# A change to a kernel

A Trainium2 kernel in raw Bass. Each change is traced through the code before it is run; then its result is given, and at the end why.

## The inputs

From the reference program:

~~~python
D_MODEL = 1024
BATCH = 1
SEQ = 256
DEPTH = 2
CHUNK = 64
Q_BLOCK = 128
N_GROUPS = 4
GROUP_WIDTH = D_MODEL // N_GROUPS
D_MIX = N_GROUPS * GROUP_WIDTH
HEAD_DIM = 64
N_HEADS_G = GROUP_WIDTH // HEAD_DIM
DIFF_D = HEAD_DIM // 2
Q_LORA = 256
KV_LORA = 128
QK_NOPE = 64
QK_ROPE = 32
V_HEAD = HEAD_DIM
ROPE_THETA = 10000.0
IDX_HEADS = 8
IDX_DIM = 32
TOPK_MAX = 256
BAND_CHUNKS = 8
REL_CLIP = 128
D_FF = 2816
N_EXPERTS = 8
TOP_K = 2
D_FF_EXPERT = 3584
N_DENSE = (DEPTH + 1) // 2
N_MOE = DEPTH // 2
EPS = 1e-6
IN_LAYOUT = (
    ('a_q', N_HEADS_G * 2 * DIFF_D), ('a_k', N_HEADS_G * 2 * DIFF_D), ('a_v', N_HEADS_G * 2 * DIFF_D),
    ('b_qd', Q_LORA), ('b_kvd', KV_LORA), ('b_kr', QK_ROPE),
    ('c_q', GROUP_WIDTH), ('c_k', GROUP_WIDTH), ('c_v', GROUP_WIDTH),
    ('c_qi', IDX_HEADS * IDX_DIM), ('c_ki', IDX_DIM), ('c_wi', IDX_HEADS),
    ('d_q', GROUP_WIDTH), ('d_k', GROUP_WIDTH), ('d_v', GROUP_WIDTH),
)
DEPTH_2 = 1
N_HEADS_NA = 8
GRID_W = 64
def setup_inputs(seed=0):
    out = dict(first_inputs(seed))
    for name, value in second_inputs(seed + 1).items():
        if name != "x":
            out[name + "_2"] = value
    return out
def setup_inputs(seed=0):
    import zlib
    import numpy as np
    out = dict(_drawn_inputs(seed))
    spreads = {}
    factors = {'mla_q_norm_g': 8.0, 'band_rel_bias': 2.978, 'ffn2_post_g_2': 3.524}
    for name, (base, spread) in spreads.items():
        noise = np.random.default_rng([zlib.crc32(name.encode()), seed]).standard_normal(out[name].shape)
        drawn = base * np.exp(spread * noise) if base else spread * noise
        out[name] = jnp.asarray(drawn.astype(out[name].dtype))
    for name, factor in factors.items():
        out[name] = (out[name] * factor).astype(out[name].dtype)
    return out
~~~

## The kernel

This version passes the check below. Parts that the changes do not touch are left out, as marked.

~~~python
import math
from contextlib import ExitStack
import concourse.bass as bass
import numpy as np
from concourse import mybir
F32 = mybir.dt.float32
F32R = mybir.dt.float32r
BF16 = mybir.dt.bfloat16
I32 = mybir.dt.int32
ALU = mybir.AluOpType
ACT = mybir.ActivationFunctionType
AX_X = mybir.AxisListType.X
P = 128
T = 256
NB = T // P
D = 1024
# ... lines 17 to 22 left out
LAYERS = 2
# ... lines 24 to 46 left out
MOE_CHUNK = OUT1_CHUNK + 4
# ... lines 48 to 59 left out
ADA_CHUNKS = LAYERS * 6 * 4
ADA_EARLY = 8
ADA_MID = 26
ADA_IN_B = 5
COL = {}
_at = 0
for _name, _n in (("mix_g", 16), ("ffn_g", 16), ("f1_g", 8), ("mp_g", 8), ("f2_g", 8), ("out_g", 8), ("ada_b", 96),
                  ("q_g", 4), ("kv_g", 2), ("c", 8)):
    COL[_name] = _at
    _at += _n
N_COLS = _at
# ... lines 71 to 78 left out
        self.kind, self.half, self.layer, self.gi = kind, half, layer, gi
# ... lines 80 to 82 left out
        self.kind, self.b, self.part, self.g, self.layer, self.su = kind, b, part, g, g.layer, su
# ... lines 84 to 86 left out
def attention_plan():
    groups, units = [], []
    count = {"su": 0, "bi": 0, "pu": 0, "fill": 0, "idx": 0, "comb": 0}
    def take(name):
        count[name] += 1
        return count[name] - 1
    for layer in range(LAYERS + 1):
        kinds = "ABCD" if layer < LAYERS else ["N0", "N1", "L0", "L1"]
        first = len(groups)
        for kind in kinds:
            groups.append(Group(kind[0], int(kind[1]) if len(kind) > 1 else 0, layer, len(groups)))
        for g in groups[first:]:
            g.fill0 = count["fill"]
            g.n_fills = {"A": 2, "B": 10, "C": 4, "D": 2, "N": 2, "L": 2}[g.kind]
            count["fill"] += g.n_fills
        for g in groups[first:]:
# ... lines 103 to 117 left out
GROUPS, UNITS = attention_plan()
# ... lines 119 to 129 left out
def piece_no(chunk, half=0):
# ... lines 131 to 154 left out
def program(nc, d):
    with ExitStack() as ctx:
# ... lines 157 to 173 left out
        gate_mix = sb("gate_mix", [P, D])
        gate_ffn = sb("gate_ffn", [P, D])
        Z = sb("Z", [P, Z_WORDS])
# ... lines 177 to 181 left out
        ident, ones = unit[:, 0:P], unit[:, P:2 * P]
        cols = sb("cols", [P, N_COLS])
        cossin = sb("cossin", [P, NB, 2, 16])
        gdiff = sb("gdiff", [P, LAYERS, HD])
        modc = sb("modc", [P, 32])
# ... lines 187 to 198 left out
        ps = ctx.enter_context(nc.psum_tensor("ps", [P, 8, 512], F32))
# ... lines 200 to 213 left out
        ada_acc = Z[:, 0:6 * D].rearrange("p (m n) -> p m n", m=6)
# ... lines 215 to 259 left out
        ada_half, ada_used = sem("ada_half"), sem("ada_used")
# ... lines 261 to 265 left out
        mod_ps, mod_ready, mod_cols = sem("mod_ps"), sem("mod_ready"), sem("mod_cols")
        sq_ready, xn_ready, xt_ps, xt_ready = (sem(n) for n in ("sq_ready", "xn_ready", "xt_ps", "xt_ready"))
        gemm_out = sem("gemm_out")
# ... lines 269 to 277 left out
        dve_chain, root_in, root_out, half_ready = (sem(n) for n in ("dve_chain", "root_in", "root_out", "half_ready"))
        moe_sems = []
        for sweep, tag in enumerate(("", "_overflow")):
# ... lines 281 to 283 left out
            if sweep == 0:
                m.update(full=full, hi_ready=hi_ready, lo_ready=lo_ready, piece_done=piece_done,
                         first=piece_no(MOE_CHUNK), freed=piece_no(MOE_CHUNK))
            else:
                m.update(full=full_o, lo_ready=lo_ready_o, hi_ready=sem("hi_ready_overflow"),
                         piece_done=sem("piece_done_overflow"), first=0, freed=SPLITS)
# ... lines 290 to 300 left out
        def _(sp):
            sp.dma_start(X[:, :, :], d["x"].rearrange("a (b p) n -> p (a b) n", p=P)).then_inc(x_in, 16)
            def load_chunks(first, count):
# ... lines 304 to 307 left out
                stream_turns(sp, count, 1, first, load)
# ... lines 309 to 333 left out
        def _(pool):
            def load_ada(a, turn=0):
                before = a - ADA_RING if a >= ADA_EARLY + ADA_RING else a - ADA_EARLY
                pool.wait_ge(ada_used, turn * ADA_RING + (before + 1))
                src = ada[bass.ds(turn * ADA_RING + a, 1)].rearrange("a p n -> (a p) n")
                pool.dma_start(ada_ring[:, a % ADA_RING, :], src).then_inc(ada_full[a % ADA_RING], 16)
            def load_adas(first, count):
                with pool.Fori(0, count // ADA_RING) as turn:
                    for a in range(first, first + ADA_RING):
# ... lines 343 to 358 left out
            load_adas(ADA_EARLY, ADA_RING)
            root(0, 2)
            us = units_of(0)
            for n, u in enumerate(us):
                if n == 0:
                    root(0, 4)
                    for a in range(ADA_EARLY, ADA_EARLY + ADA_IN_B):
                        load_ada(a + ADA_RING)
                a = ADA_EARLY + ADA_IN_B + n
# ... lines 368 to 370 left out
                    root(4, 8)
            root(0, 2)
            load_adas(ADA_RING + ADA_MID, ADA_CHUNKS - ADA_RING - ADA_MID)
            root(0, 2)
            attention_roots()
            pool.wait_ge(mod_ready, 12)
            pool.dma_start(Z[:, TRI_AT:TRI_AT + 2 * P], d["tri_iota"]).then_inc(late_in, 16)
            pool.dma_start(Z[:, RW_AT:RW_AT + 64], d["router"]).then_inc(late_in, 16)
            pool.dma_start(Z[:, LNM_AT:LNM_AT + 512], d["lnm"]).then_inc(late_in, 16)
            pool.dma_start(Z[:, NA_AT:NA_AT + 4096], d["na"]).then_inc(late_in, 16)
            pool.dma_start(Z[:, DIL_AT:DIL_AT + 4096], d["dil"]).then_inc(late_in, 16)
            root(0, 2)
            pool.dma_start(final_g, d["rows"][4:5, :].broadcast_to([P, D])).then_inc(rows_in, 16)
            pool.dma_start(f1_post_g, d["rows"][5:6, :].broadcast_to([P, D])).then_inc(rows_in, 16)
            pool.wait_ge(x_ready, 8)
            pool.dma_start(gate_mix[:, :], d["rows"][6:7, :].broadcast_to([P, D])).then_inc(rows_in2, 16)
            pool.dma_start(gate_ffn[:, :], d["rows"][7:8, :].broadcast_to([P, D])).then_inc(rows_in2, 16)
            for lo, hi in ((4, 6), (0, 2), (4, 6), (0, 2), (0, 4), (4, 6), (0, 2), (4, 6)):
                root(lo, hi)
        @block.tensor
        def _(pe):
            def mark(s):
                nc.tensor.matmul(ps[0:1, 7, 0:2], zero[:, 0:1], finite[:, 0:2], start=True, stop=True,
                                 skip_group_check=True).then_inc(s, 1)
            def transpose_x(t):
                for j in range(4):
                    for kt in (2 * j, 2 * j + 1):
                        for b in range(NB):
                            m = nc.tensor.transpose(ps[:, j, (kt % 2) * T + b * P:(kt % 2) * T + (b + 1) * P],
                                                    XN[:, b, kt * P:(kt + 1) * P], ident[:, :])
                    m.then_inc(xt_ps, 1)
            def product(out, xh, xl, at, n, last):
                slot, c = at
                wh, wl = WH[:, slot, c:c + 512], WL[:, slot, c:c + 512]
                nc.tensor.matmul(out, xh, wh, start=n, stop=False, skip_group_check=True)
                nc.tensor.matmul(out, xh, wl, start=False, stop=False, skip_group_check=True)
                return nc.tensor.matmul(out, xl, wh, start=False, stop=last, skip_group_check=True)
            def up_piece(chunk, half, turn, banks, pair):
                pe.wait_ge(lo_ready, turn * (2 * RING) + (piece_no(chunk, half) + 1))
                for b in range(NB):
                    for i in range(2):
                        kt = 2 * pair + i
                        xs = slice(b * P, (b + 1) * P)
# ... lines 414 to 421 stand in the diff
                    for pair in range(4):
                        up_piece(GEMM_CHUNK[g] + 2 * q + pair // 2, pair % 2, 0, banks, pair)
            def clear_y(banks):
                for j in banks:
                    nc.tensor.matmul(ps[:, j, :], zero[:, :], finite, start=True, stop=False,
                                     skip_group_check=True)
            def ffn(i):
                n0 = FFN_CHUNK[i]
                h0 = FF_STEPS * i
                clear_y(range(4))
                def turn_both():
                    for b in range(NB):
                        for f in range(2):
                            m = nc.tensor.transpose(ps[:, 6 + b, f * P:(f + 1) * P], hbuf[:, b, f * P:(f + 1) * P], ident[:, :])
                    m.then_inc(hT_ps, 1)
                def down_piece(chunk, f, turn, last):
                    pe.wait_ge(lo_ready, turn * (2 * RING) + (piece_no(chunk, f) + 1))
                    for b in range(NB):
                        for half in range(2):
                            m = product(ps[:, 2 * b + half, :], hTH[:, b, f, :], hTL[:, b, f, :],
                                        (piece_no(chunk, f) % SPLITS, half * 512), False, last and f == 1)
                    m.then_inc(piece_done, 1)
                for pair in range(4):
                    up_piece(n0 + pair // 2, pair % 2, 0, (4, 5), pair)
                def step(n, turn, s):
                    k = turn * 2 + (h0 + 1 + s)
                    for pair in range(4):
                        if pair == 0:
                            pe.wait_ge(h_ready, k)
                        up_piece(n + pair // 2, pair % 2, turn, (4, 5), pair)
                        if pair == 0:
                            turn_both()
                    pe.wait_ge(hT_ready, k)
                    for f in range(2):
                        down_piece(n + 2, f, turn, False)
                stream_turns(pe, FF_STEPS - 1, 3, n0 + 2, step)
                pe.wait_ge(h_ready, h0 + FF_STEPS)
                turn_both()
# ... lines 460 to 479 stand in the diff
                f = g.fill0
                def wanted(i):
                    return first <= i < end
                def begin(f):
                    if f >= 1:
                        pe.wait_ge(filled, f)
                def tiles(srcs):
                    for i, src in enumerate(srcs):
                        for b in range(NB):
                            a = src(b)
                            m = nc.tensor.transpose(ps[0:a.shape[-1], 7, i * T + b * P:i * T + (b + 1) * P], a, ident[:, :])
                    return m
                def pair(col):
                    return [lambda b, c=c: PROJ[:, b, c:c + P] for c in (col, col + P)]
                if g.kind in "AD" or g.kind in "NL":
                    base = {"A": (A_Q, A_K), "D": (D_Q, D_K)}.get(g.kind)
                    if base is None:
                        h0 = (8 if g.kind == "L" else 0) + 4 * g.half
                        base = (h0 * HD, D + h0 * HD)
                    for c in base:
                        begin(f)
                        tiles(pair(c)).then_inc(fill_ps, 1)
                        f += 1
                if g.kind == "C":
                    for c in (C_Q, C_K, C_QI):
                        begin(f)
                        tiles(pair(c)).then_inc(fill_ps, 1)
                        f += 1
                    begin(f)
                    pe.wait_ge(c_ready, g.layer + 1)
                    tiles([lambda b: PROJ[:, b, C_KIREP:C_KIREP + P]]).then_inc(fill_ps, 1)
                if g.kind == "B":
                    if wanted(0):
                        begin(f)
                        pe.wait_ge(latent_in, 32 * (g.layer + 1))
                        pe.wait_ge(b_normed, g.layer + 1)
                        tiles(pair(B_QD)).then_inc(fill_ps, 1)
                    if wanted(1):
                        begin(f + 1)
                        tiles([lambda b: PROJ[:, b, B_KVD:B_KVD + P]]).then_inc(fill_ps, 1)
                    for b in range(NB):
                        if wanted(2 + b):
# ... lines 522 to 603 left out
            def route():
# ... lines 605 to 613 left out
                nc.tensor.matmul(ps[:, 7, 8:16], ones[:, :], r_sel[:, 0, :], start=False, stop=True)
                nc.tensor.matmul(ps[:, 7, 16:24], ones[:, :], r_sel[:, 0, :], start=True, stop=False)
                nc.tensor.matmul(ps[:, 7, 16:24], ones[:, :], r_sel[:, 1, :], start=False, stop=True).then_inc(rank_ps, 1)
            def experts(m):
                def piece(local, half, turn, e_pieces):
                    pe.wait_ge(m["lo_ready"], turn * (2 * RING) + e_pieces + (m["first"] + 2 * local + half + 1))
# ... lines 620 to 639 left out
                def gather(number):
                    pe.wait_ge(m["psel"], number)
# ... lines 642 to 646 left out
                def scatter(number):
                    pe.wait_ge(m["ye_ready"], number)
# ... lines 649 to 652 left out
                        mm.then_inc(m["sc_ps"], 1)
                clear_y(range(2))
                if m["sweep"] == 1:
                    for _ in range(SPLITS):
                        mark(m["piece_done"])
                gather(1)
                with pe.Fori(0, EXPERTS) as e:
                    turn_e = e * (EX_CHUNKS // RING)
                    e_pieces = e * (2 * EX_CHUNKS)
                    k_e = e * EX_STEPS
                    pe.wait_ge(m["xg_ready"], e + 1)
                    ups(0, 0, 0, e_pieces, range(4))
                    scatter(e + 1)
                    ups(2, 1, 0, e_pieces, range(1))
                    pe.wait_ge(m["h_ready"], k_e + 1)
                    turn_h(0)
                    ups(2, 1, 0, e_pieces, range(1, 4))
                    pe.wait_ge(m["sc_added"], e * 2 + 2)
                    clear_y(range(2))
                    pe.wait_ge(m["hT_ready"], k_e + 1)
                    downs(4, 0, 0, e_pieces, False)
                    with pe.Fori(0, (EX_STEPS - 2) // 2) as t:
                        for par in range(2):
                            local = 5 + 3 * par
                            k = t * 2 + k_e + (2 + par)
                            ups(local, par, t, e_pieces, range(1))
                            pe.wait_ge(m["h_ready"], k)
                            turn_h(1 - par)
                            ups(local, par, t, e_pieces, range(1, 4))
                            pe.wait_ge(m["hT_ready"], k)
                            downs(local + 2, 1 - par, t, e_pieces, False)
                    pe.wait_ge(m["h_ready"], k_e + EX_STEPS)
                    turn_h(1)
                    pe.wait_ge(m["wsel"], e + 1)
                    for b in range(NB):
                        mm = nc.tensor.transpose(ps[:, 6, b * P:(b + 1) * P], WSEL[:, b, :], ident[:, :])
                    mm.then_inc(m["ct_ps"], 1)
                    gather(e + 2)
                    pe.wait_ge(m["hT_ready"], k_e + EX_STEPS)
                    downs(EX_CHUNKS - 1, 1, 0, e_pieces, True)
                scatter(EXPERTS + 1)
                pe.wait_ge(m["sc_added"], 2 * EXPERTS + 2)
# ... lines 695 to 702 stand in the diff
                gemm(2 * layer)
                pe.wait_ge(gemm_out, 2 * sum(GEMM_GROUPS[:2 * layer + 1]))
# ... lines 705 to 718 stand in the diff
                    ffn(0)
                else:
                    route()
                    experts(moe_sems[0])
                    pe.wait_ge(route_ready, 1)
                    over = pe.value_load(flag[0:1, 0:1], min_val=0, max_val=1)
                    with pe.If(over > 0):
                        experts(moe_sems[1])
            pe.wait_ge(xn_ready, 10)
            transpose_x(6)
            pe.wait_ge(xt_ready, 28)
            ffn(1)
            pe.wait_ge(xn_ready, 12)
            transpose_x(7)
            pe.wait_ge(xt_ready, 32)
            gemm(4)
            attention(2)
            pe.wait_ge(xn_ready, 14)
            transpose_x(8)
            pe.wait_ge(xt_ready, 36)
            gemm(5)
            pe.wait_ge(xn_ready, 16)
            transpose_x(9)
            pe.wait_ge(xt_ready, 40)
            ffn(2)
        @block.scalar
        def _(act):
            def loads(pairs, s):
                for dst, src in pairs:
                    act.dma_start(dst, src).then_inc(s, 16)
            loads([(cols[:, :], d["cols"])], cols_in)
            loads([(unit[:, :], d["unit"])], cols_in)
            act.wait_ge(cols_in, 32)
            act.activation(csilu[:, :], cols[:, COL["c"]:COL["c"] + KT], ACT.Silu).then_inc(csilu_ready, 1)
            act.wait_ge(ada_ahead[3], 16)
            loads([(lam_in, d["lam"].broadcast_to([P, 256]).rearrange("p (l n) -> p l n", l=LAYERS)),
                   (gate_mix[:, :], d["rows"][0:1, :].broadcast_to([P, D])),
                   (gate_ffn[:, :], d["rows"][1:2, :].broadcast_to([P, D])),
                   (gdiff[:, :, :].rearrange("p l n -> p (l n)"), d["gdiff"].broadcast_to([P, LAYERS * HD])),
                   (cossin[:, :, :, :].rearrange("p b c n -> p (b c n)"), d["cossin"]),
                   (alibi[:, :], d["alibi"]), (cmask[:, :], d["cmask"]), (band[:, :], d["band"][0])], const_in)
            def squares(t):
# ... lines 761 to 764 left out
                if t == 8:
                    for b in range(NB):
                        for half in range(2):
                            cs = slice(half * 512, (half + 1) * 512)
                            act.activation(YB[:, b, cs], XN[:, b, cs], ACT.Square,
# ... lines 770 to 784 left out
            def ahead_hi(first):
                for half in range(SPLITS):
                    split_hi(first + half // 2, half % 2)
# ... lines 788 to 834 left out
            def result_squares(src, number, s, count):
                for b in range(NB):
                    act.wait_ge(s, count - 1 + b)
                    act.activation(XN[:, b, :], src[:, b, :], ACT.Square,
                                   accum_out=ss[:, 4 + b:5 + b]).then_inc(res_sq, 1)
            def copy_fills(g, first, end):
                qk = QK[:, g.gi % 2, :]
                f = g.fill0
                def fill(f, dst, src, scale=1.0, last=True):
                    if not first <= f - g.fill0 < end:
# ... lines 845 to 857 left out
                if g.kind == "B":
                    for i, (c, w) in enumerate(((B_QD, 256), (B_KVD, 128)) if first == 0 else ()):
# ... lines 860 to 864 left out
                    for kt in range(2):
                        at = COL["q_g"] + 2 * g.layer + kt
                        fill(f, qk[:, kt * T:(kt + 1) * T], ps[:, 7, kt * T:(kt + 1) * T], cols[:, at:at + 1], kt == 1)
                    at = COL["kv_g"] + g.layer
                    fill(f + 1, qk[:, 512:768], ps[:, 7, 0:T], cols[:, at:at + 1])
# ... lines 870 to 875 left out
            def probabilities(u):
                par = u.su % 2
                if u.su >= 2:
                    name, number = release(UNITS[u.su - 2])
                    act.wait_ge({"idx": idx_added, "comb": combined, "pT": pT_ps}[name], number)
# ... lines 881 to 886 left out
                for h in range(4):
                    s = head_slot(h)
                    ins = act.activation(PR[:, par, s, 0:u.nk], src[:, s, 0:u.nk], ACT.Exp, bias=nmax[:, par, s:s + 1],
# ... lines 890 to 907 left out
            def route():
                act.wait_ge(route_max, 1)
                for b in range(NB):
                    act.activation(r_exp[:, b, :], r_logit[:, b, 0:8], ACT.Exp, bias=r_nv1[:, b:b + 1])
                    ins = act.activation(r_e2[:, b:b + 1], r_top[:, b, 1:2], ACT.Exp, bias=r_nv1[:, b:b + 1])
                ins.then_inc(route_exp, 1)
            def experts(m):
# ... lines 915 to 927 left out
                def gathered(number):
                    act.wait_ge(m["xg_ps"], number)
                    for j in range(KT):
                        ins = act.activation(XG[:, j, :], ps[:, 2 + j // 4, (j % 4) * P:(j % 4 + 1) * P], ACT.Identity,
                                             scale=xscale[:, j:j + 1], bias=modc[:, 16 + j:17 + j])
                    ins.then_inc(m["xg_full"], 1)
                    act.wait_ge(m["xg_full"], number)
# ... lines 935 to 974 left out
            for layer in range(LAYERS):
# ... lines 976 to 978 left out
                if layer == 1:
                    loads([(gate_ffn[:, :], d["rows"][3:4, :].broadcast_to([P, D]))], gates_in)
                else:
                    act.wait_ge(ada_used, ADA_EARLY)
# ... lines 983 to 1000 left out
                if layer == 0:
                    loads([(gate_mix[:, :], d["rows"][2:3, :].broadcast_to([P, D]))], gates_in)
# ... lines 1003 to 1012 left out
            ahead_hi(FFN_CHUNK[1])
            squares(6)
            xt_split_hi(6)
            ffn(1)
            result_squares(YB, 1, y_out, 4)
            ahead_hi(GEMM_CHUNK[4])
            squares(7)
            xt_split_hi(7)
            gemm_copy(4)
            attention(2)
            squares(8)
            ahead_hi(GEMM_CHUNK[5])
            xt_split_hi(8)
            gemm_copy(5)
            result_squares(YB, 2, gemm_out, 2 * sum(GEMM_GROUPS))
            ahead_hi(FFN_CHUNK[2])
            squares(9)
            xt_split_hi(9)
            ffn(2)
            result_squares(YB, 3, y_out, 6)
        @block.vector
        def _(dve):
            linked = [0]
            def link(ins):
                linked[0] += 1
                ins.then_inc(dve_chain, 1)
                dve.wait_ge(dve_chain, linked[0])
            def ada_step(a, turn=0, m6=None):
                q = a % 4
                acc = ada_acc[:, (a % 24) // 4, :] if m6 is None else ada_acc[:, bass.ds(m6, 1), :].rearrange("p a n -> p (a n)")
                if m6 is None and ADA_RING <= a < ADA_EARLY:
                    dve.wait_ge(ada_ahead[a - ADA_RING], 16)
                    w = ada_places[a - ADA_RING]
                else:
                    loads = (a if a < ADA_RING else a - len(ADA_AHEAD)) // ADA_RING + 1
                    dve.wait_ge(ada_full[a % ADA_RING], turn * (16 * 4 // ADA_RING) + 16 * loads)
                    w = ada_ring[:, a % ADA_RING, :]
                if q == 0:
                    nc.vector.tensor_scalar(acc, w[:, 0:D], csilu[:, 0:1], None, ALU.mult).then_inc(ada_half, 1)
                else:
                    dve.wait_ge(ada_used, turn * 4 + a)
                    nc.vector.scalar_tensor_tensor(acc, w[:, 0:D], csilu[:, 2 * q:2 * q + 1], acc, ALU.mult,
                                                   ALU.add).then_inc(ada_half, 1)
# ... lines 1056 to 1081 stand in the diff
                    ins = nc.vector.tensor_scalar(out, sums, 1.0 / width, EPS, ALU.mult, ALU.add)
                roots[0] += 1
                ins.then_inc(root_in, 1)
                dve.wait_ge(root_out, roots[0])
            def normalise(t):
                dve.wait_ge(sq_ready, SQUARES[t])
                if t == 8:
                    inverse_root((rstd[:, 0:4], ss[:, 0:4], 512))
                    for b in range(NB):
                        for half in range(2):
                            cs = slice(half * 512, (half + 1) * 512)
                            ins = nc.vector.tensor_scalar(XN[:, b, cs], XN[:, b, cs],
                                                          rstd[:, 2 * b + half:2 * b + half + 1], None, ALU.mult)
                        ins.then_inc(xn_ready, 1)
                else:
                    inverse_root((rstd[:, 0:2], ss[:, 0:2], D))
                    for b in range(NB):
                        nc.vector.tensor_scalar(XN[:, b, :], X[:, b, :], rstd[:, b:b + 1], None,
                                                ALU.mult).then_inc(xn_ready, 1)
            def copy_xt(t):
                gain = {6: "f1_g", 7: "mp_g", 8: "out_g", 9: "f2_g"}.get(t)
                for j in range(4):
                    dve.wait_ge(xt_ps, 4 * t + j + 1)
                    if t in (1, 4):
                        nc.vector.tensor_copy(XT[:, 2 * j:2 * j + 2, :].rearrange("p k n -> p (k n)"), ps[:, j, :]).then_inc(xt_full, 1)
                        continue
                    for kt in (2 * j, 2 * j + 1):
                        src = ps[:, j, (kt % 2) * T:(kt % 2 + 1) * T]
                        if gain:
                            at = COL[gain] + kt
                            ins = nc.vector.tensor_scalar(XT[:, kt, :], src, cols[:, at:at + 1], None, ALU.mult)
                        else:
                            sh = (0 if t % 3 == 0 else 16) + kt
                            ins = nc.vector.tensor_scalar(XT[:, kt, :], src, xscale[:, kt:kt + 1], modc[:, sh:sh + 1],
                                                          ALU.mult, ALU.add)
                    ins.then_inc(xt_ready if t == 5 else xt_full, 1)
                if t == 5:
                    return
                for j in range(4):
                    dve.wait_ge(xt_hi, 4 * SPLIT_NO[t] + j + 1)
                    ks = slice(2 * j, 2 * j + 2)
                    nc.vector.tensor_tensor(XTL[:, ks, :], XT[:, ks, :], XTH[:, ks, :].bitcast(F32),
                                            ALU.subtract).then_inc(xt_ready, 1)
# ... lines 1125 to 1135 left out
            def add_gated(gate, s, count):
                for b in range(NB):
                    dve.wait_ge(s, count - 1 + b)
                    link(nc.vector.tensor_tensor(YB[:, b, :], YB[:, b, :], gate[:, :], ALU.mult))
                    nc.vector.tensor_tensor(X[:, b, :], X[:, b, :], YB[:, b, :], ALU.add).then_inc(x_ready, 1)
            def add_normed(row, number, factor):
                dve.wait_ge(res_sq, 2 * number)
                inverse_root((rstd[:, 4:6], ss[:, 4:6], D))
                for b in range(NB):
                    link(nc.vector.scalar_tensor_tensor(YB[:, b, :], YB[:, b, :], rstd[:, 4 + b:5 + b], row,
                                                        ALU.mult, ALU.mult))
                    nc.vector.scalar_tensor_tensor(X[:, b, :], YB[:, b, :], factor, X[:, b, :], ALU.mult,
                                                   ALU.add).then_inc(x_ready, 1)
# ... lines 1149 to 1180 left out
            def bias_table(u):
                at = 0 if u.b == 0 else 512
                if u.kind in "AC":
                    return alibi[:, at:at + 4 * u.nk].rearrange("p (s k) -> p s k", s=4)
                if u.kind == "D":
                    return band[:, at:at + 4 * u.nk].rearrange("p (s k) -> p s k", s=4)
                if u.kind == "B":
                    at = 0 if u.b == 0 else 128
                    return cmask[:, at:at + u.nk].unsqueeze(1).broadcast_to([P, 4, u.nk])
                return (na_bias if u.kind == "N" else dil_bias)[:, u.b, u.g.half]
            def bias(u):
# ... lines 1192 to 1197 left out
                link(nc.vector.scalar_tensor_tensor(src, src, scale, bias_table(u), ALU.mult, ALU.add))
                if u.kind == "C":
                    link(nc.vector.tensor_tensor(src, src, SEL[u.b].unsqueeze(1).broadcast_to([P, 4, u.nk]), ALU.add))
                nc.vector.tensor_reduce(nmax[:, par, :], src, AX_X, ALU.max, negate=True).then_inc(biased, 1)
            def index_add(u):
# ... lines 1203 to 1205 left out
                for h in range(4):
                    src = PR[:, par, head_slot(h), 0:nk]
                    at = 0 if b == 0 else 128
                    prev = cmask[:, at:at + nk] if u.part == 0 and h == 0 else work[0]
                    ins = nc.vector.scalar_tensor_tensor(work[0], src, w16[:, b, 4 * u.part + h:4 * u.part + h + 1], prev,
                                                         ALU.mult, ALU.add)
                    if h < 3:
                        link(ins)
# ... lines 1214 to 1218 left out
                for r in range(N_SEL // 8):
                    link(nc.vector.max(top8[:, :], work[r % 2]))
                    link(nc.vector.match_replace(work[1 - r % 2], top8[:, :], work[r % 2], TAKEN))
                link(nc.vector.tensor_scalar(SEL[b], work[0], TAKEN / 1.5, MASK, ALU.is_gt, ALU.mult))
            def finish(u):
# ... lines 1224 to 1231 left out
                link(nc.vector.reciprocal(rden[:, par, :], den[:, par, :]))
                if u.comb is None:
                    return
                link(nc.vector.tensor_scalar(rden[:, par, :], rden[:, par, :], lamc[:, 4 + u.layer:5 + u.layer], None, ALU.mult))
# ... lines 1236 to 1239 left out
                link(ins)
                for h in range(4):
                    s = head_slot(h)
                    p0, p1 = PR[:, 1 - par, s, 0:u.nk], PR[:, par, s, 0:u.nk]
                    ins = nc.vector.scalar_tensor_tensor(p0, p1, rden[:, par, h:h + 1], p0, ALU.mult, ALU.add)
                ins.then_inc(combined, 1)
            def store(u):
# ... lines 1247 to 1255 left out
                link(nc.vector.tensor_copy(dst, src))
                link(nc.vector.tensor_tensor(sq, dst, dst, ALU.mult))
                link(nc.vector.tensor_reduce(rstd[:, 4:8], sq, AX_X, ALU.add))
                inverse_root((rstd[:, 4:8], rstd[:, 4:8], HD))
                link(nc.vector.tensor_tensor(dst, dst, rstd[:, 4:8].unsqueeze(2).broadcast_to([P, 4, HD]), ALU.mult))
                nc.vector.tensor_tensor(dst, dst, gdiff[:, u.layer, :].unsqueeze(1).broadcast_to([P, 4, HD]),
                                        ALU.mult).then_inc(mixed, 1)
            def rope(x, b):
# ... lines 1264 to 1270 left out
                link(nc.vector.tensor_tensor(TR[:, 3, 0:n], x2, cos, ALU.mult))
                nc.vector.tensor_tensor(x1, TR[:, 0, 0:n], TR[:, 1, 0:n], ALU.subtract)
                link(nc.vector.tensor_tensor(x2, TR[:, 2, 0:n], TR[:, 3, 0:n], ALU.add))
# ... lines 1274 to 1284 left out
            def prepare(g):
                if g.kind == "B":
# ... lines 1287 to 1293 left out
                    if g.layer == 0:
                        for a in range(ADA_EARLY, ADA_EARLY + ADA_IN_B):
# ... lines 1296 to 1304 left out
            def attention(layer):
                us = units_of(layer)
                dve.wait_ge(gemm_out, 2 * sum(GEMM_GROUPS[:2 * layer + 1]))
                bias(us[0])
                for n, u in enumerate(us):
# ... lines 1310 to 1313 left out
                    if n + 1 < len(us) and us[n + 1].kind != "I":
                        bias(us[n + 1])
                    finish(u)
                    if layer == 0 and ADA_EARLY + ADA_IN_B + n < ADA_MID:
                        ada_step(ADA_EARLY + ADA_IN_B + n)
# ... lines 1319 to 1321 left out
            def route():
# ... lines 1323 to 1325 left out
                link(nc.vector.memset(r_take, -3.0e38))
                dve.wait_ge(route_ps, 1)
                link(nc.vector.tensor_copy(r_logit[:, :, 0:8], ps[:, 7, 0:16].rearrange("p (b n) -> p b n", b=NB)))
                for b in range(NB):
                    ins = nc.vector.max(r_top[:, b, :], r_logit[:, b, 0:8])
                link(ins)
                nc.vector.tensor_scalar(r_nv1, r_top[:, :, 0:1].rearrange("p b a -> p (b a)"), -1.0, None, ALU.mult).then_inc(route_max, 1)
                link(nc.vector.tensor_copy(r_take[:, :, 0:2], r_top[:, :, 0:2]))
                for b in range(NB):
                    ins = nc.vector.match_replace(r_marked[:, b, :], r_take[:, b, :], r_logit[:, b, :], 3.0e38)
                link(ins)
                nc.vector.tensor_scalar(r_sel, r_marked[:, :, 0:8], 1.0e38, None, ALU.is_ge).then_inc(route_sel, 1)
                dve.wait_ge(route_exp, 1)
                link(nc.vector.tensor_scalar(r_den, r_e2, 1.0, None, ALU.add))
                link(nc.vector.reciprocal(r_den, r_den))
                dve.wait_ge(route_sel, 1)
                link(nc.vector.tensor_tensor(r_comb, r_exp, r_sel, ALU.mult))
                link(nc.vector.tensor_tensor(r_comb, r_comb, r_den.unsqueeze(2).broadcast_to([P, NB, 8]), ALU.mult))
                dve.wait_ge(rank_ps, 1)
                link(nc.vector.scalar_tensor_tensor(r_rank[:, :, 0:8], ps[:, 7, 0:16].rearrange("p (b n) -> p b n", b=NB), 1000.0,
                                                    r_sel, ALU.add, ALU.mult))
                link(nc.vector.tensor_scalar(r_rank[:, :, 0:8], r_rank[:, :, 0:8], -1000.0, None, ALU.add))
                link(nc.vector.tensor_reduce(r_cnt[0:1, :], ps[0:1, 7, 16:24], AX_X, ALU.max))
                link(nc.vector.memset(YB, 0.0))
                nc.vector.tensor_scalar(flag[:, :], r_cnt[0:1, :], float(P), None, ALU.is_gt).then_inc(route_ready, 1)
            def experts(m):
                def lo(local, half, turn, e_pieces):
                    raw, slot = expert_piece(local, half)
                    dve.wait_ge(m["hi_ready"], turn * (2 * RING) + e_pieces + (m["first"] + 2 * local + half + 1))
# ... lines 1355 to 1365 left out
                def gathered_lo(number):
                    dve.wait_ge(m["xg_hi"], number)
                    nc.vector.tensor_tensor(XGL, XG, XGH.bitcast(F32), ALU.subtract).then_inc(m["xg_ready"], 1)
                def take_rank(column):
                    return nc.vector.tensor_scalar(r_rk, r_rank[:, :, column].rearrange("p b a -> p (b a)"),
                                                   -float(P) * m["sweep"], None, ALU.add)
# ... lines 1372 to 1375 left out
                def add_scattered(number):
                    for b in range(NB):
                        dve.wait_ge(m["sc_ps"], number + b)
                        nc.vector.tensor_tensor(YB[:, b, :], YB[:, b, :],
                                                ps[:, 2 - 2 * b:4 - 2 * b, :].rearrange("p j n -> p (j n)"),
                                                ALU.add).then_inc(m["sc_added"], 1)
# ... lines 1382 to 1402 left out
                    nc.vector.tensor_copy(r_cb, r_comb[:, :, bass.ds(e, 1)].rearrange("p b a -> p (b a)")).then_inc(m["sel_copied"], 1)
                    dve.wait_ge(m["sel_copied"], e + 2)
                    for b in range(NB):
                        ins = nc.vector.tensor_scalar(WSEL[:, b, :], PSEL[:, b, :], r_cb[:, b:b + 1], None, ALU.mult)
                    ins.then_inc(m["wsel"], 1)
                    dve.wait_ge(m["wsel"], e + 1)
                    select()
                    with dve.Fori(0, (EX_STEPS - 2) // 2) as t:
                        for par in range(2):
                            local = 5 + 3 * par
                            k = t * 2 + k_e + (2 + par)
                            for pair in range(4):
                                lo(local + pair // 2, pair % 2, t, e_pieces)
                                if pair == 0:
                                    h_product(1 - par, k)
                            hT_low(1 - par, k)
                            for half in range(2):
                                lo(local + 2, half, t, e_pieces)
                    for half in range(2):
                        lo(EX_CHUNKS - 1, half, 0, e_pieces)
                        if half == 0:
                            h_product(1, k_e + EX_STEPS)
                    hT_low(1, k_e + EX_STEPS)
                    gathered_lo(e + 2)
                add_scattered(2 * EXPERTS + 1)
            def lambdas():
                dve.wait_ge(const_in, 16 * N_CONST)
                v = lam_in.rearrange("p l (i a n) -> p l i a n", i=2, a=2)
                for l in range(LAYERS):
                    for i in range(2):
                        link(nc.vector.tensor_tensor(lam_pr[:, l, 32 * i:32 * (i + 1)], v[:, l, i, 0, :], v[:, l, i, 1, :], ALU.mult))
                nc.vector.tensor_reduce(lamc[:, 4:8], lam_pr[:, :, :].rearrange("p l (i n) -> p (l i) n", i=2), AX_X,
                                        ALU.add).then_inc(lam_exp_in, 1)
                dve.wait_ge(lam_exp_out, 1)
                for l in range(LAYERS):
                    lam_init = 0.8 - 0.6 * math.exp(-0.3 * l)
                    link(nc.vector.tensor_tensor(lamc[:, 4 + l:5 + l], lamc[:, 2 * l + 1:2 * l + 2], lamc[:, 2 * l:2 * l + 1],
                                                 ALU.subtract))
                    link(nc.vector.tensor_scalar(lamc[:, 4 + l:5 + l], lamc[:, 4 + l:5 + l], -lam_init, None, ALU.add))
                    link(nc.vector.tensor_scalar(gdiff[:, l, :], gdiff[:, l, :], 1.0 - lam_init, None, ALU.mult))
            nc.vector.memset(zero[:, :], 0.0).then_inc(zero_ready, 1)
            dve.wait_ge(csilu_ready, 1)
            for a in range(ADA_EARLY):
# ... lines 1446 to 1452 stand in the diff
                ahead_lo(GEMM_CHUNK[2 * layer] + 1)
                gemm_lo(2 * layer)
                if layer == 0:
                    lambdas()
                attention(layer)
                if layer == 1:
# ... lines 1459 to 1471 stand in the diff
                copy_xt(3 * layer + 2)
                if layer == 0:
                    ahead_lo(FFN_CHUNK[0] + 1)
                    ffn(0)
                    add_gated(gate_ffn, y_out, 2)
                else:
                    route()
                    experts(moe_sems[0])
                    dve.wait_ge(route_ready, 1)
                    over = dve.value_load(flag[0:1, 0:1], min_val=0, max_val=1)
                    with dve.If(over > 0):
                        experts(moe_sems[1])
                        dve.wait_ge(moe_sems[1]["sc_added"], 2 * EXPERTS + 2)
                    add_gated(gate_ffn, moe_sems[0]["sc_added"], 2 * EXPERTS + 2)
            dve.wait_ge(res_sq, 2)
            dve.wait_ge(rows_in, 32)
            inverse_root((rstd[:, 4:6], ss[:, 4:6], D))
            for b in range(NB):
                nc.vector.scalar_tensor_tensor(X[:, b, :], X[:, b, :], rstd[:, 4 + b:5 + b], final_g, ALU.mult,
                                               ALU.mult).then_inc(x_ready, 1)
            ahead_lo(FFN_CHUNK[1])
            normalise(6)
            copy_xt(6)
            ahead_lo(FFN_CHUNK[1] + 1)
            for b in range(NB):
                for g in range(2):
                    link(nc.vector.tensor_tensor(dil_bias[:, b, g], dil_bias[:, b, g],
                                                 lnm[:, b, :].unsqueeze(1).broadcast_to([P, 4, T]), ALU.add))
            ffn(1)
            add_normed(f1_post_g, 2, 0.5)
            ahead_lo(GEMM_CHUNK[4])
            normalise(7)
            copy_xt(7)
            ahead_lo(GEMM_CHUNK[4] + 1)
            gemm_lo(4)
            attention(2)
            normalise(8)
            ahead_lo(GEMM_CHUNK[5])
            copy_xt(8)
            ahead_lo(GEMM_CHUNK[5] + 1)
            gemm_lo(5)
            dve.wait_ge(rows_in2, 32)
            add_normed(gate_mix[:, :], 3, 1.0)
# ... lines 1515 to 1519 left out
            add_normed(gate_ffn[:, :], 4, 0.5)
# ... lines 1521 to 1543 left out
def arrays_of(i):
# ... lines 1545 to 1577 left out
    ada = i["ada_w"].reshape(LAYERS, 4, 2, P, 6, D).transpose(0, 4, 1, 3, 2, 5).reshape(ADA_CHUNKS, P, CHW)
    cols = np.concatenate([columns(v) for v in (
# ... lines 1580 to 1585 left out
    out = dict(
        x=i["x"], stream=stream, ada=ada, cols=cols, rows=rows,
        lam=i["diff_lambda"].reshape(1, 256), gdiff=i["diff_norm_g"].reshape(1, 128),
        unit=np.concatenate([np.eye(P), np.ones((P, P))], axis=1), cossin=cossin,
# ... lines 1590 to 1605 left out
~~~

## The check

Each version is built for the chip and then run in the instruction-level simulator with its race detector on. The run must end, and the outputs must be finite and agree with the reference within bounds. A version can fail by a data race, a semaphore race, a deadlock, NaN or inf, wrong values, a read of memory that it has not written, or a refusal by the build. The simulator fills memory that was never written with NaN and refuses most reads of bytes that still belong to an earlier tile.

## Change 1, to the kernel above

~~~diff
--- before.py
+++ after.py
@@ -414,8 +414,16 @@
                         m = product(ps[:, banks[b], :], XTH[:, kt, xs], XTL[:, kt, xs],
                                     (piece_no(chunk, half) % SPLITS, i * 512), kt == 0, kt == KT - 1)
                 m.then_inc(piece_done, 1)
+            def gate_modulation(layer):
+                pe.wait_ge(ada_used, (24, ADA_CHUNKS)[layer])
+                for half in range(2):
+                    mod_row(2, half, half)
+                mod_columns(3, 2, 2, (24, ADA_CHUNKS)[layer])
+                mod_row(5, 0, 3)
             def gemm(g):
                 for q in range(GEMM_GROUPS[g]):
+                    if g in (1, 3) and q == 1:
+                        gate_modulation(g // 2)
                     if q >= 2:
                         pe.wait_ge(gemm_out, 2 * sum(GEMM_GROUPS[:g]) + 2 * (q - 1))
                     banks = [4 + 2 * (q % 2) + b for b in range(NB)]
@@ -460,20 +468,16 @@
                 pe.wait_ge(hT_ready, h0 + FF_STEPS)
                 for f in range(2):
                     down_piece(n0 + FF_CHUNKS - 1, f, 0, True)
-            def mod_columns(first, count, fills_before, ada_needed):
+            def mod_columns(first, count, bank, ada_needed):
                 pe.wait_ge(ada_used, ada_needed)
-                if fills_before:
-                    pe.wait_ge(mod_ready, fills_before)
                 for i, m6 in enumerate(range(first, first + count)):
                     for j in range(KT):
                         c = i * KT + j
-                        m = nc.tensor.matmul(ps[:, 6, c:c + 1], ada_acc[:, m6, j * P:(j + 1) * P], ones[:, 0:1],
+                        m = nc.tensor.matmul(ps[:, bank, c:c + 1], ada_acc[:, m6, j * P:(j + 1) * P], ones[:, 0:1],
                                              start=True, stop=True)
                 m.then_inc(mod_ps, 1)
-            def mod_rows(m6, fills_before):
-                for half in range(2):
-                    pe.wait_ge(mod_ready, fills_before + half)
-                    nc.tensor.matmul(ps[:, 6, :], ones[:, :], ada_acc[:, m6, half * 512:(half + 1) * 512],
+            def mod_row(m6, half, bank):
+                    nc.tensor.matmul(ps[:, bank, :], ones[:, :], ada_acc[:, m6, half * 512:(half + 1) * 512],
                                      start=True, stop=True).then_inc(mod_ps, 1)
             def fills(g, first, end):
                 qk = QK[:, g.gi % 2, :]
@@ -695,8 +699,7 @@
             pe.wait_ge(zero_ready, 1)
             pe.wait_ge(cols_in, 32)
             for layer in range(LAYERS):
-                chunks = (24, ADA_CHUNKS)[layer]
-                mod_columns(0, 2, 6 * layer, (ADA_EARLY, ADA_CHUNKS)[layer])
+                mod_columns(0, 2, 6, (ADA_EARLY, ADA_CHUNKS)[layer])
                 pe.wait_ge(xn_ready, 2 * NORM_NO[3 * layer])
                 transpose_x(3 * layer)
                 pe.wait_ge(xt_ready, 4 * (3 * layer + 1))
@@ -705,14 +708,12 @@
                 attention(layer)
                 pe.wait_ge(mixed, pu_end(layer))
                 transpose_x(3 * layer + 1)
-                pe.wait_ge(ada_used, chunks)
-                mod_rows(2, 6 * layer + 1)
-                mod_columns(3, 2, 6 * layer + 3, chunks)
-                mod_rows(5, 6 * layer + 4)
-                pe.wait_ge(mod_ready, 6 * (layer + 1))
                 pe.wait_ge(xt_ready, 4 * (3 * layer + 2))
                 gemm(2 * layer + 1)
+                pe.wait_ge(mod_ready, 6 * layer + 2)
+                mod_row(5, 1, 0)
                 pe.wait_ge(xn_ready, 2 * NORM_NO[3 * layer + 2])
+                pe.wait_ge(mod_ready, 6 * (layer + 1))
                 transpose_x(3 * layer + 2)
                 pe.wait_ge(xt_ready, 4 * (3 * layer + 3))
                 if layer == 0:
@@ -1056,26 +1057,23 @@
                 dve.wait_ge(ada_half, turn * 4 + (a + 1))
                 nc.vector.scalar_tensor_tensor(acc, w[:, D:2 * D], csilu[:, 2 * q + 1:2 * q + 2], acc, ALU.mult,
                                                ALU.add).then_inc(ada_used, 1)
-            def mod_columns_add(first, layer, number):
+            def mod_columns(first, layer, number, bank):
                 dve.wait_ge(mod_ps, number)
                 at = COL["ada_b"] + 48 * layer + 8 * first
                 to = 0 if first == 0 else 16
-                link(nc.vector.tensor_tensor(modc[:, to:to + 16], ps[:, 6, 0:16], cols[:, at:at + 16], ALU.add))
-                g = COL["mix_g" if first == 0 else "ffn_g"] + 8 * layer
-                return to, g
-            def mod_columns(first, layer, number):
-                to, g = mod_columns_add(first, layer, number)
-                nc.vector.tensor_copy(ps[0:1, 6, 0:1], modc[0:1, 0:1]).then_inc(mod_ready, 1)
+                nc.vector.tensor_tensor(modc[:, to:to + 16], ps[:, bank, 0:16], cols[:, at:at + 16],
+                                        ALU.add).then_inc(mod_ready, 1)
+                dve.wait_ge(mod_ready, number)
             def set_xscale(first, layer):
                 to = 0 if first == 0 else 16
                 g = COL["mix_g" if first == 0 else "ffn_g"] + 8 * layer
                 link(nc.vector.scalar_tensor_tensor(xscale[:, :], modc[:, to + 8:to + 16], 1.0, cols[:, g:g + 8],
                                                     ALU.add, ALU.mult))
-            def mod_rows(gate, bias, number):
+            def mod_rows(gate, bias, number, banks):
                 for half in range(2):
                     dve.wait_ge(mod_ps, number + half)
                     cs = slice(half * 512, (half + 1) * 512)
-                    nc.vector.tensor_tensor(gate[:, cs], ps[:, 6, :], bias[:, cs], ALU.add).then_inc(mod_ready, 1)
+                    nc.vector.tensor_tensor(gate[:, cs], ps[:, banks[half], :], bias[:, cs], ALU.add).then_inc(mod_ready, 1)
             roots = [0]
             def inverse_root(*parts):
                 for out, sums, width in parts:
@@ -1446,7 +1444,7 @@
                 ada_step(a)
             for layer in range(LAYERS):
                 ahead_lo(GEMM_CHUNK[2 * layer])
-                mod_columns(0, layer, 1 + 6 * layer)
+                mod_columns(0, layer, 1 + 6 * layer, 6)
                 set_xscale(0, layer)
                 normalise(3 * layer)
                 copy_xt(3 * layer)
@@ -1459,13 +1457,15 @@
                     dve.wait_ge(gates_in, 32)
                 ahead_lo(GEMM_CHUNK[2 * layer + 1])
                 copy_xt(3 * layer + 1)
-                mod_rows(gate_mix, gate_mix, 6 * layer + 2)
-                mod_columns(3, layer, 6 * layer + 4)
-                mod_rows(gate_ffn, gate_ffn, 6 * layer + 5)
                 ahead_lo(GEMM_CHUNK[2 * layer + 1] + 1)
                 gemm_lo(2 * layer + 1)
+                mod_rows(gate_mix, gate_mix, 6 * layer + 2, (0, 1))
+                dve.wait_ge(mod_ready, 6 * layer + 3)
                 add_gated(gate_mix, gemm_out, 2 * sum(GEMM_GROUPS[:2 * layer + 2]))
+                mod_columns(3, layer, 6 * layer + 4, 2)
                 set_xscale(3, layer)
+                mod_rows(gate_ffn, gate_ffn, 6 * layer + 5, (3, 0))
+                dve.wait_ge(mod_ready, 6 * layer + 6)
                 if layer == 0:
                     ahead_lo(FFN_CHUNK[0])
                 normalise(3 * layer + 2)
~~~

### Trace

1. Hunks in order.
 - PE gains `gate_modulation(layer)`, called from `gemm(g)` when g is 1 or 3 and q is 1. It touches PSUM banks 0, 1, 2, 3, `ada_acc` and `mod_ps`.
 - PE `mod_columns` takes a bank in place of a `mod_ready` wait. `mod_rows` becomes `mod_row(m6, half, bank)`, with no wait.
 - PE layer loop: the first columns stay in bank 6. The block between `transpose_x(3l+1)` and the gemm goes. After the gemm come a `mod_ready` wait, `mod_row(5, 1, 0)` and, before `transpose_x(3l+2)`, `mod_ready >= 6(l+1)`.
 - DVE `mod_columns` drops the PSUM copy, increments `mod_ready` on the add and waits for it. `mod_rows` takes banks.
 - DVE layer loop: the modulation moves behind `gemm_lo`, around `add_gated`.

2. `mod_ps` counts. PE, layer 0: columns(0) gives 1; rows 2/half 0 and half 1 give 2 and 3; columns(3) gives 4; row 5 half 0 gives 5; half 1 gives 6. Layer 1 gives 7 to 12. DVE waits for 1, then 2 and 3, then 4, then 5 and 6; for layer 1, 7, 8, 9, 10, 11, 12. Banks pair up as 6; 0, 1; 2; 3, 0 on both sides. Each count names the matmul that filled the bank read.

3. `mod_ready` counts. DVE produces 1, then 2, 3, then 4, then 5, 6. The self wait `dve.wait_ge(mod_ready, number)` uses 6l+1 and 6l+4, exactly the value that the add just made. All increments come from the vector queue, whose FIFO order the Trainium skill's tensor engine page states, so no other increment can meet a wait.

4. Banks 0-3 at the start of `gate_modulation`. Could DVE still be reading `transpose_x(1)` there? PE passed `pe.wait_ge(xt_ready, 4 * (3 * layer + 2))` before the gemm. For t = 1, `copy_xt` reads all four banks with `tensor_copy(...).then_inc(xt_full, 1)`, and only after them issues the XTL subtracts that increment `xt_ready`, each behind `xt_hi`. The body of ACT's `xt_split_hi` is left out, but the subtracts also follow the copies on the FIFO vector queue, and XTL is computed from XT. The banks are free at 8 (layer 0) and 20 (layer 1).

5. Does anything else use banks 0-3 during this gemm? The products use `banks = [4 + 2 * (q % 2) + b ...]`, so 4, 5 for q = 0 and 6, 7 for q = 1. `GEMM_GROUPS` is not printed, but YB is 1024 wide and each group is 512 wide, so two groups follow and q == 1 occurs. ACT copies banks 4-7. DVE on banks 0-3 and PE on 6, 7 never share a bank. The bank 4, 5 groups have their `stop` before q = 1 begins.

6. Reuse of bank 0. `mod_row(5, 1, 0)` follows `pe.wait_ge(mod_ready, 6 * layer + 2)`. Value 2 is the increment on the `gate_mix` half 0 add, the read of bank 0. Layer 1: 8, the same instruction. Bank 3 and bank 2 are each written once, until `transpose_x(3l+2)` rewrites 0-3 behind `mod_ready >= 6(l+1)`, which covers every modulation read.

7. Bank 6 without the old waits. Layer 0: PE writes columns into it, DVE reads, and PE writes it again in gemm(0), q = 1. Between stand the self wait on `mod_ready` 1 and the later `xt_ready` 4 increments, which PE waits for. Layer 1: before its columns, bank 6 held `turn_both` output of ffn(0); PE already waited for `hT_ready` of the last step there. The removed wait for `mod_ready` 6 is now made earlier, before `transpose_x(2)`.

8. Circular waiting? `gate_modulation` at q = 1 waits only for `ada_used` 24 (or 48). Chunk 23 is stepped by DVE in attention(0), since 13 + n runs up to 25, before `copy_xt(1)`. For layer 1, 48 was already needed by the first columns. DVE runs `gemm_lo(1)` first; it needs `hi_ready`, and PE does not wait for DVE's modulation until after all pieces. Then DVE takes `mod_ps` 2, makes 2 and 3, waits for `gemm_out` (pieces done), makes 4, takes 5, and at last needs 6, for which PE needs only `mod_ready` 2. No cycle.

9. `ada_acc` is now read later. Could layer 1 chunks overwrite m6 2-5 too early? In attention(0) DVE steps 24 and 25, which write m6 0; `mod_columns(0, ...)` of layer 0 read it long before. The loads from `ADA_RING + ADA_MID` on are issued by Pool only after the root of normalise(2). With the ring at most 4 (`16 * 4 // ADA_RING`), chunks up to 29 can exist before that, reaching m6 1 at most. Normalise(2) comes after DVE saw `mod_ps` 6. The reads are over by then. The place of the later steps is left out, but this holds wherever it is.

10. Layer 1 end: Pool overwrites Z after `pool.wait_ge(mod_ready, 12)`. That value now comes after gemm(3), behind `mod_ps` 12, so PE has finished reading. Pool's next `root(0, 2)` serves normalise(5), which DVE reaches only after making 12; no deadlock, and `late_in` merely arrives later. Could YB alias `ada_acc`? In layer 0 the half-built chunks 24, 25 live through gemm(1)'s output, so that would already destroy them.

11. Same-engine reads on DVE. The skill's vector page warns that the drain does not protect a read after write. `gate_mix` is written, then `dve.wait_ge(mod_ready, 6 * layer + 3)`, then read. `gate_ffn` is covered by 6l+6. `modc` is covered by the self wait before `set_xscale`, which links. The bias rows for layer 1 are behind `dve.wait_ge(gates_in, 32)`; in layer 0 `lambdas` waited for `const_in`. The reload of `gate_mix` by ACT has its waits in omitted lines; its earlier safety had to rest on `add_gated`, which still reads last.

12. `modc[:, 16:32]` and `xscale` written later: readers are `copy_xt(3l+2)` and the expert gather, both afterwards; `copy_xt(3l+1)` takes the plain copy branch for t 1 and 4. Operands: one PSUM input per add, fp32, legal. Names: `mod_row` and `mod_columns` are closures bound before `gemm` is called; no printed call uses an old signature, and `chunks` has no remaining printed use.

13. Weighing: no fault found. The riskiest access is `mod_row(5, 1, 0)` into bank 0 while DVE may still read the first gate half; `pe.wait_ge(mod_ready, 6 * layer + 2)` closes it. Residual doubt lies in unprinted ACT lines that might wait for `mod_ready`. The forecast is a pass.

Verdict before the run: it passes the check (chance of passing: 90 in 100).

### Result

The version passed the check. It also gave the right result on a Trainium2 chip.

## Why change 1 passed

A near version failed with a data race:

~~~text
RaceCondition: Single-core race (core 0)
READ(gate_mix) without proper synchronization with prior op WRITE(gate_mix) which is DVE instruction #279, but this READ is only synchronized with DVE instructions through #278.
Prior Instruction I-6600 : DVE TensorTensor wait:S[mod_ps]>=2 out=[dt.float32@gate_mix_set:[[1024, 128], [1, 512]]] in=[dt.float32@ps_set:[[4096, 128], [1, 512]], dt.float32@gate_mix_set:[[1024, 128], [1, 512]]] op=AluOpType.add  update:S[mod_ready]++1
[cut]
~~~

From that version to this one:

~~~diff
--- before.py
+++ after.py
@@ -1461,8 +1461,10 @@
                 gemm_lo(2 * layer + 1)
                 mod_rows(gate_mix, gate_mix, 6 * layer + 2, (0, 1))
+                dve.wait_ge(mod_ready, 6 * layer + 3)
                 add_gated(gate_mix, gemm_out, 2 * sum(GEMM_GROUPS[:2 * layer + 2]))
                 mod_columns(3, layer, 6 * layer + 4, 2)
                 set_xscale(3, layer)
                 mod_rows(gate_ffn, gate_ffn, 6 * layer + 5, (3, 0))
+                dve.wait_ge(mod_ready, 6 * layer + 6)
                 if layer == 0:
                     ahead_lo(FFN_CHUNK[0])
~~~

The easiest place to break is the vector queue around `gate_mix`. `mod_rows` writes its two halves by two adds, each with `.then_inc(mod_ready, 1)`, and `add_gated` then reads the whole row by `YB[:, b, :], gate[:, :]`. Its own wait is on `gemm_out`, raised from another engine's work, and says nothing about those adds. The near version's message names this: the prior write is the add that waits for `mod_ps` >= 2, which is layer 0's half 0, and the read is ordered only through DVE instruction #278 while the write is #279. The reader is not printed in the message; it is likely the multiply in `add_gated`.

`dve.wait_ge(mod_ready, 6 * layer + 3)` closes it: 3 in layer 0 and 9 in layer 1 are reached only when both halves are complete. The deciding rule is in the message, and the vector engine page agrees: the drain does not make a read after write safe on that engine.

The second added wait, 6 and 12, covers `gate_ffn`; no run of a version lacking only that one is shown. Across engines, PE overwrites bank 0 only after `mod_ready` 2 or 8, the increment on the add that read it, and reuses banks 0-3 for the transpose only after 6 or 12.

The trace in hindsight. The forecast was right. Step 11 decided it: it set the write of `gate_mix`, the wait for 6l+3 and the read side by side, the very pair of the near version's message. Steps 4 and 6 closed the PSUM reuse. Step 13 ranked bank 0 as the riskiest access, though the near run broke at `gate_mix`. The doubts left on unprinted ACT lines, that they might wait for `mod_ready` (step 13) or reload `gate_mix` too early (step 11), are settled by the pass in the simulator and the right result on the chip. Step 5 took the group count from widths, since `GEMM_GROUPS` is not printed, and step 10's remark on YB rested on an inference that is too weak: chunks 24 and 25 lie in m6 0 alone, so they say nothing of YB over m6 2 to 5, which are now read during gemm(1). The pass, not the step, settles that.

To carry over. When semaphore-signalled writes are moved next to their reader on the same vector queue, check that the reader waits for the count of the last write; a wait on another engine's semaphore that says nothing about those writes does not order them.
